# A change to a kernel

A Trainium2 kernel in raw Bass. Each change is traced through the code before it is run; then its result is given, and at the end why.

## The inputs

From the reference program:

~~~python
D_MODEL = 1024
BATCH = 1
SEQ = 256
DEPTH = 2
GRID_W = 64
CTX_LEN = 256
N_EVEN = (DEPTH + 1) // 2
N_ODD = DEPTH // 2
HEAD_DIM = 64
ATTN_HEADS = 8
KV_HEADS = 2
GQA_GROUP = ATTN_HEADS // KV_HEADS
WINDOW = 128
ATTN_BLOCK = 128
ROPE_BASE = 10000.0
GMLP_GROUPS = 8
GMLP_DIM = 64
CHUNK = 128
Q_W = ATTN_HEADS * HEAD_DIM
KV_W = KV_HEADS * HEAD_DIM
A_W = GMLP_GROUPS * GMLP_DIM
IN_W = Q_W + 2 * KV_W + 2 * A_W
MIX_W = Q_W + A_W
POOL_WINDOWS = (2, 4, 8, 16)
POOL_GROUPS = 4
POOL_DIM = D_MODEL // POOL_GROUPS
PEER_HEADS = 8
PEER_NKEYS = 128
PEER_EXPERTS = PEER_NKEYS * PEER_NKEYS
PEER_TOPK = 16
PEER_DKEY = 256
PEER_DHALF = PEER_DKEY // 2
PEER_BLOCK = 128
N_MOD = 6
EPS = 1e-6
N_HEADS = D_MODEL // HEAD_DIM
SB_HEADS = N_HEADS // 4
DIL_HEADS = N_HEADS - SB_HEADS
DIL_PATTERNS = ((128, 1), (512, 4), (2048, 16))
DIL_GROUP_HEADS = DIL_HEADS // len(DIL_PATTERNS)
OUT_WIDTH = (SB_HEADS + DIL_GROUP_HEADS) * HEAD_DIM
BLOCK = 128
N_BUCKETS = 32
D_FF = 2816
def setup_inputs(seed=0):
    out = dict(first_inputs(seed))
    for name, value in second_inputs(seed + 1).items():
        if name != "x":
            out[name + "_2"] = value
    return out
def setup_inputs(seed=0):
    import zlib
    import numpy as np
    out = dict(_drawn_inputs(seed))
    spreads = {}
    factors = {'norm1_g': 3.052,
     'attn_sink': 64.0,
     'gmlp_b_s': 4.895,
     'pool_scale': 5.198,
     'attn_q_norm_2': 8.0,
     'attn_k_norm_2': 8.0,
     'rw_w1_2': 8.0,
     'rw_w2_2': 8.0,
     'rw_a0_2': 2.88,
     'rw_a1_2': 3.211,
     'rw_a2_2': 3.201,
     'rw_kk_2': 28.752,
     'rw_lnx_b_2': 23.297,
     'rw_lnx_g_2': 2.943}
    for name, (base, spread) in spreads.items():
        noise = np.random.default_rng([zlib.crc32(name.encode()), seed]).standard_normal(out[name].shape)
        drawn = base * np.exp(spread * noise) if base else spread * noise
        out[name] = __import__('jax').numpy.asarray(drawn.astype(out[name].dtype))
    for name, factor in factors.items():
        out[name] = (out[name] * factor).astype(out[name].dtype)
    return out
~~~

## The kernel

This version passes the check below. Parts that the changes do not touch are left out, as marked.

~~~python
import numpy as np
import concourse.bass as bass
from concourse import mybir
F32 = mybir.dt.float32
U32 = mybir.dt.uint32
F32R = mybir.dt.float32r
ALU = mybir.AluOpType
ACT = mybir.ActivationFunctionType
AX = mybir.AxisListType.X
P = 128
SEQ = 256
NT = SEQ // P
# ... lines 13 to 17 left out
HD = 64
# ... lines 19 to 29 left out
BLK = 256
# ... lines 31 to 34 left out
RH = 16
C = 32
CH = P // C
# ... lines 38 to 82 left out
    half = N_BUCKETS // 2
# ... lines 84 to 98 left out
        self.sem, self.n = nc.alloc_semaphore(name), 0
    def up(self, ins, by=1):
        ins.then_inc(self.sem, by)
        self.n += by
        return self.n
class Kit:
    def __init__(self, nc, dram):
        self.nc, self.dram, self.counts, self.taken = nc, dram, {}, 0
        self.bank = [nc.alloc_psum_tensor(f"bank{i}", [P, 512], F32) for i in range(8)]
        self.step = {e: Count(nc, f"{e}_step") for e in ("dve", "act", "pool")}
# ... lines 109 to 115 left out
    def dve(self, ins):
        self.nc.vector.wait_ge(self.step["dve"].sem, self.step["dve"].up(ins))
    def act(self, ins):
        self.nc.scalar.wait_ge(self.step["act"].sem, self.step["act"].up(ins))
    def roots(self, act, jobs):
        ready, made = self.count("variance_ready"), self.count("root_made")
        for i, (dst, src) in enumerate(jobs):
# ... lines 123 to 128 left out
    def load(self, eng, dst, src, slow=False):
# ... lines 130 to 133 left out
        self.ring = nc.alloc_sbuf_tensor("weight_ring", [P, SLOTS, 2048], F32)
        self.landed = [nc.alloc_semaphore(f"block_landed{i}") for i in range(SLOTS)]
        self.multiplied = nc.alloc_semaphore("block_multiplied")
# ... lines 137 to 208 left out
def transpose_tokens_split(kit, src, hi, lo, kc=KD):
    jobs = []
    for T in range(NT):
# ... lines 212 to 215 left out
def transpose_tokens(kit, src, dstT, kc=KD):
    jobs = []
    for T in range(NT):
# ... lines 219 to 222 left out
def norm(kit, x, gain, shift, out, load=(), scale=None, ahead=None):
# ... lines 224 to 255 left out
def norm_split(kit, x, gain, scale, shift, out, hi, lo, g_row=None):
# ... lines 257 to 262 left out
    bank = lambda j: kit.bank[j][:, :].rearrange("p (n t) -> p n t", n=4)
# ... lines 264 to 306 left out
def linear_split(kit, src, nblocks, transposed, evacuate, on_dve=False, slots=2, extra=None, extra_evacuate=None,
# ... lines 308 to 313 left out
    with kit.sb("x_high", [P, KD, SEQ], F32R) as x_hi, kit.sb("x_low", [P, KD, SEQ], F32R) as x_lo, \
# ... lines 315 to 320 left out
        with nc.Block() as block:
# ... lines 322 to 339 left out
            def _(pe):
                for b in range(nblocks):
# ... lines 342 to 355 left out
                    for half in range(2):
                        o = kit.bank[b % 4][:, half * BLK:(half + 1) * BLK]
                        cols = slice(half * P, (half + 1) * P)
# ... lines 359 to 402 left out
def add_gated(kit, x, tmp, gate):
    nc = kit.nc
    def evacuate(b, bank):
        cols = slice(b * BLK, (b + 1) * BLK)
# ... lines 407 to 410 left out
def copy_out(kit, dst):
    def evacuate(b, bank):
        return kit.nc.scalar.copy(dst[:, :, b * BLK:(b + 1) * BLK], bank)
    return evacuate
class ModRows:
    def __init__(self, kit, dram):
        self.kit, self.dram = kit, dram
# ... lines 418 to 422 left out
        self.at = {"multiply": 0, "add": 0, "fetch": 0, "store": 0}
# ... lines 424 to 427 left out
    def stored_at(self, vector):
        assert self.vectors.index(vector) < self.at["store"]
        return 16 * self.at["store"]
# ... lines 431 to 437 left out
    def multiply(self, pe, n):
        for b in range(self.at["multiply"], self.at["multiply"] + n):
# ... lines 440 to 445 left out
        self.at["multiply"] += n
    def add(self, dve, n):
        for b in range(self.at["add"], self.at["add"] + n):
# ... lines 449 to 454 left out
        self.at["add"] += n
# ... lines 456 to 461 left out
    def store(self, sp, v):
        l, which = self.vectors[v]
# ... lines 464 to 466 left out
        self.at["store"] += 1
    def fetch(self, sp, n):
        for b in range(self.at["fetch"], self.at["fetch"] + n):
# ... lines 470 to 474 left out
        self.at["fetch"] += n
    def finish(self, sp):
        for v in range(self.at["store"], len(self.vectors)):
            self.store(sp, v)
def opening(kit, dram, rows, bias, xc, hcT, x_hi, x_lo):
# ... lines 480 to 490 left out
    with kit.sb("ss", [P, 3, 2 * NT]) as ss, kit.sb("junk", [P, D]) as junk, \
            kit.sb("first_rows", [P, 2, BLK]) as part, kit.sb("columns", [P, 5 * KD]) as cols, kit.sb("c_silu", [P, 2, KD]) as cs, \
# ... lines 493 to 498 left out
        def _(sp):
            cols_in.up(sp.dma_start(cols[:], dram["columns"]), 16)
# ... lines 501 to 508 left out
            for dst, _, src in bias:
                rows.biased.up(sp.dma_start(dst, src), 16)
            W.issue(sp, nb + SLOTS)
        @block.tensor
        def _(pe):
# ... lines 514 to 518 left out
            def column(v):
                pe.wait_ge(copied.sem, v + 1)
                pe.wait_ge(consts_in.sem, 16)
                for i in range(2):
                    mm = nc.tensor.matmul(kit.bank[6][:, 16 * v + 8 * i:16 * v + 8 * i + 8], part[:, v, i * P:(i + 1) * P],
# ... lines 524 to 547 left out
        def _(act):
            act.wait_ge(cols_in.sem, 16)
            siluced.up(nc.scalar.activation(cs[:].rearrange("p v k -> p (v k)"), cols[:, 0:2 * KD], ACT.Silu))
# ... lines 551 to 555 left out
            for j in range(4, 8):
                i, k = jobs[j]
                act.wait_ge(turned.sem, t0 + j + 1)
                out_c.up(nc.scalar.copy(hcT[:, k:k + 4, (i - NT) * P:(i - NT + 1) * P],
                                        kit.bank[j % 4][:, :].rearrange("p (n t) -> p n t", n=4)))
            for k in range(KD):
                act.wait_ge(shaped.sem, k + 1)
                high.up(nc.scalar.copy(x_hi[:, k, :], hT[:, k, :]))
# ... lines 564 to 567 left out
        def _(dve):
# ... lines 569 to 578 left out
            def part_copy(v):
                dve.wait_ge(multiplied, MOD_CHUNKS * (v + 1))
                copied.up(nc.vector.tensor_copy(part[:, v, :], kit.bank[4 + v][:, 0:BLK]))
# ... lines 582 to 599 left out
            for i in range(2):
                src = kit.bank[6][:, 0:32].rearrange("p (a i j v) -> p a i j v", a=2, i=2, j=4)[:, :, i]
                bias_col = cols[:, 2 * KD:4 * KD].rearrange("p (a j i) -> p a j i", a=2, i=2)[:, :, :, i]
# ... lines 603 to 605 left out
            kit.dve(nc.vector.scalar_tensor_tensor(out=gains[:], in0=sc[:, 1], scalar=1.0,
                                                   in1=cols[:, 4 * KD:5 * KD].unsqueeze(2).to_broadcast([P, KD, 2]),
# ... lines 608 to 618 left out
def attend(kit, units, PT, cat_bank, probs_of, values_of):
# ... lines 620 to 649 left out
    def act_side(act):
        for j, (u, a, cs, last) in enumerate(jobs):
# ... lines 652 to 654 left out
            copied.up(nc.scalar.copy(PT[:, j % 4, 0:len(cs), :], kit.bank[j % 4][:, 0:len(cs) * P].rearrange(
                "p (n t) -> p n t", n=len(cs))))
    return pe_side, act_side, m0 + len(jobs)
def window_attention(kit, dram, proj, kvc, cat, gmlp_parts, load, rows_):
# ... lines 659 to 663 left out
    with kit.sb("qT", [P, GQA, SEQ]) as qT, kit.sb("kT", [P, 2 * SEQ]) as kT, kit.sb("sink", [P, HEADS]) as sink:
        with kit.sb("rot", [P, NT, nqk * HD]) as rot, kit.sb("rot2", [P, NT, nqk * HD]) as rot2, \
                kit.sb("turned", [P, NT, nqk * HD]) as turned:
            with nc.Block() as block:
                @block.sync
                def _(sp):
                    kit.load(sp, sink[:], bcast(dram["attn_sink"], HEADS))
                    for dst, src in load:
                        kit.load(sp, dst, src, slow=True)
# ... lines 673 to 818 left out
def mixer(kit, dram, rows, bias):
    with kit.sb("proj", [P, NT, Q_W + 2 * KV_W + 2 * A_W]) as proj, kit.sb("kvc", [P, NT, 2 * KV_W]) as kvc:
        with kit.sb("hcT", [P, KD, SEQ]) as hcT:
            linear_split(kit, lambda hi, lo: opening(kit, dram, rows, bias, proj[:, :, 0:D], hcT, hi, lo), 7, False, copy_out(kit, proj),
                         extra=(Q_W // BLK, hcT), extra_evacuate=lambda bank: kit.nc.scalar.copy(kvc[:], bank),
# ... lines 824 to 827 left out
        linear_split(kit, kit.h, 4, False, add_gated(kit, kit.x, tmp, g1), on_dve=True, rows=rows,
                     rows_per_block=OUT_ROWS, rows_end=True,
                     gate=(g1[:], (0, 2), rows.row(0, 2)), load=[(vec[:, 0], None, bcast(dram["norm2_g"][0:1, :], D)),
                           (vec[:, 1], (0, 4), rows.row(0, 4)), (vec[:, 2], (0, 3), rows.row(0, 3)),
                           (vec[:, 3], (0, 5), rows.row(0, 5))])
def pooling(kit, dram, rows, vec):
# ... lines 834 to 840 left out
    with kit.sb("bands", [P, G, NT, SEQ]) as bands, kit.sb("pooledT", [P, KD, SEQ]) as pT, \
# ... lines 842 to 852 left out
        with nc.Block() as block:
# ... lines 854 to 891 left out
            def _(act):
                for g in range(DIL_GROUPS):
                    act.wait_ge(rowed.sem, 2 + g)
                    row_copied.up(nc.scalar.copy(bias_rows[:, g, :], kit.bank[4 + g][0:J, :]))
                for g in range(G):
                    act.wait_ge(pooled.sem, p0 + 2 * g + 2)
                    copied.up(nc.scalar.copy(pT[:, 2 * g:2 * g + 2, :], kit.bank[g][:, :].rearrange("p (a n) -> p a n", a=2)))
# ... lines 899 to 913 left out
def peer(kit, dram, layer, rows, vec):
# ... lines 915 to 934 left out
    with kit.sb("rows", [P, ROW_SLOTS, 2 * D]) as ring, kit.sb("x_high", [P, KD, SEQ], F32R) as x_hi, \
# ... lines 936 to 947 left out
        itop, pos, part = halves(places[:, 0]), tiles_of(places[:, 1, 0:32]), pairs(places[:, 2])
# ... lines 949 to 1040 left out
        def _(act):
            def make_high(hh):
# ... lines 1043 to 1045 left out
                high_made.up(nc.scalar.copy(w_high[:], W.ring[:, (b0 + hh) % SLOTS, :]))
            def take_query(hh):
# ... lines 1048 to 1050 left out
                emptied.up(nc.scalar.copy(qT, kit.bank[hh % 2][:, :].rearrange("p (s t) -> p s t", s=2)))
            def take_scores(hh):
# ... lines 1053 to 1055 left out
                copied.up(nc.scalar.copy(sc[:], kit.bank[2][:, :].rearrange("p (t s n) -> p t s n", t=NT, s=2)))
# ... lines 1057 to 1065 left out
            for j, (T, k) in enumerate(jobs):
                act.wait_ge(turned.sem, t0 + j + 1)
                high.up(nc.scalar.copy(place(x_hi, T, k), spread(j)))
# ... lines 1069 to 1104 left out
        def _(dve):
            step = kit.step["dve"]
# ... lines 1107 to 1111 left out
            def route(g):
# ... lines 1113 to 1115 left out
                for T in tiles:
                    dve.wait_ge(copied.sem, c0 + hh + 1)
                    top16s(kit, dve, [(top[:, T, s], itop[:, T, s], sc[:, T, s], spare[:, T, s], 0) for s in range(2)])
                    dve.wait_ge(step.sem, step.n)
# ... lines 1120 to 1122 left out
                for T in tiles:
                    made = step.up(nc.vector.tensor_tensor(
# ... lines 1125 to 1127 left out
                    dve.wait_ge(step.sem, step.n)
                    if T == tiles[-1]:
                        shifted.up(nc.vector.tensor_tensor(gate[:, a:b, hh * TOPK:(hh + 1) * TOPK], best[:, a:b],
                                                           best[:, a:b, 0:1].to_broadcast([P, n, TOPK]), ALU.subtract))
                        nc.vector.tensor_scalar(part[:, 0, a:b], pos[:, a:b], 4, None, ALU.logical_shift_right)
                        kit.dve(nc.vector.tensor_scalar(part[:, 1, a:b], pos[:, a:b], 15, None, ALU.bitwise_and))
                    yield
                kit.dve(nc.vector.tensor_copy(fpart[:, :, a:b], part[:, :, a:b]))
# ... lines 1136 to 1162 left out
            def finish(T):
                dve.wait_ge(summed.sem, su0 + total - TOPK * (NT - 1 - T))
                for half, bank in enumerate(sums(T)):
                    cols = slice(half * 512, (half + 1) * 512)
                    made = nc.vector.tensor_tensor(out[:, cols], bank[:, :], g2[:, cols], ALU.mult)
# ... lines 1168 to 1218 left out
def top16s(kit, dve, jobs):
    nc = kit.nc
    step = kit.step["dve"]
    last = [n for _, _, _, _, n in jobs]
    for stage in range(5):
        for j, (values, indices, data, spare, _) in enumerate(jobs):
            if last[j]:
                dve.wait_ge(step.sem, last[j])
# ... lines 1227 to 1236 left out
            last[j] = step.up(ins)
# ... lines 1238 to 1245 left out
def swiglu(kit, dram, layer, which):
# ... lines 1247 to 1259 left out
    with kit.sb("hT_high", [P, KD, SEQ], F32R) as hT, kit.sb("hT_low", [P, KD, SEQ], F32R) as hT_low, \
# ... lines 1261 to 1268 left out
        with nc.Block() as block:
# ... lines 1270 to 1324 left out
            def _(act):
                def make_high(b, reg=None):
# ... lines 1327 to 1330 left out
                    nc.scalar.copy(hi, w).then_inc(high_made.sem, 1)
# ... lines 1332 to 1396 left out
        transpose_tokens(kit, cat, hT, kc=4)
# ... lines 1398 to 1422 left out
def turn_and_attend(kit, proj, tT, cat, QK0, V0, bias):
    cols = [i * P for i in range(4)] + [QK0 + i * P for i in range(12)]
    jobs = []
    for T in range(NT):
        for c in range(0, 16, 4):
            jobs.append(([proj[:, T, cols[c + i]:cols[c + i] + P] for i in range(4)],
# ... lines 1429 to 1463 left out
def stick_breaking(kit, proj, tT, cat):
# ... lines 1465 to 1467 left out
        kit.count(n) for n in ("sb_scored", "sb_z", "sb_log", "sb_kept", "sb_after", "sb_logw", "sb_exped", "sb_ready",
                               "sb_mixed"))
    base = {c: c.n for c in (scored, zed, logged, kept, summed, logw, weighed, ready, mixed)}
    with kit.sb("z", [P, H, NT, SEQ]) as z, kit.sb("lg", [P, H, NT, SEQ]) as lg, kit.sb("lk", [P, H, NT, SEQ]) as lk, \
# ... lines 1472 to 1497 left out
        def _(act):
# ... lines 1499 to 1511 left out
            nc.scalar.copy(cat[:, :, 0:H * HD], kit.bank[0][:, :].rearrange("p (t n) -> p t n", t=NT))
# ... lines 1513 to 1589 left out
def load_only(kit, pairs):
    loaded = kit.count("loaded")
    l0 = loaded.n
    with kit.nc.Block() as block:
        @block.sync
        def _(sp):
            for dst, src in pairs:
                kit.load(sp, dst, src)
            sp.wait_ge(loaded.sem, l0 + 16 * len(pairs))
def vector_only(kit, body, roots=(), load=()):
    loaded = kit.count("loaded")
    l0 = loaded.n
    with kit.nc.Block() as block:
        @block.sync
        def _(sp):
            for dst, src in load:
                kit.load(sp, dst, src)
# ... lines 1607 to 1614 left out
def time_mix(kit, dram):
# ... lines 1616 to 1619 left out
    with sb("R", [P, NT, D]) as R, sb("K", [P, NT, D]) as K, sb("V", [P, NT, D]) as V, sb("A", [P, NT, D]) as A, \
            sb("KK", [P, NT, D]) as KK, sb("G", [P, NT, D]) as G, sb("bonus", [P, NT, RH]) as bonus, \
            sb("chunk_decay", [P, KD, NT, CH]) as PC:
        with sb("L", [P, NT, D]) as L, sb("mixT", [P, 6 * KD]) as mixT:
            mix = projections(kit, dram, R, K, V, A, L, mixT)
            with sb("ln", [P, 2, D]) as ln, sb("key_rows", [P, 3, D]) as rows, sb("chunk_table", [P, P + 2 * C]) as chunks:
                low_rank(kit, dram, mix, A, L, G, rows, chunks)
                wkv(kit, dram, R, K, V, A, KK, L, rows, chunks, ln, bonus, PC)
                finish_mix(kit, R, V, G, bonus, ln)
        mix_out(kit, R)
def project_mixes(kit, shift, mix, scratch, out):
# ... lines 1631 to 1637 left out
    with kit.sb("mix_high", [P, 2, KD, SEQ], F32R) as x_hi, kit.sb("mix_low", [P, 2, KD, SEQ], F32R) as x_lo, \
# ... lines 1639 to 1659 left out
        def _(act):
            for b in range(nb + slots):
                if b in split_before:
# ... lines 1663 to 1666 left out
                    mix_high.up(nc.scalar.copy(x_hi[:, m % 2], tmp[m % 2]))
                if b < nb:
# ... lines 1669 to 1671 left out
                    high_made.up(nc.scalar.copy(high[:, b % slots, :], W.ring[:, (b0 + b) % SLOTS, :]))
                if b >= slots:
                    e = b - slots
                    act.wait_ge(W.multiplied, b0 + e + 1)
                    emptied.up(nc.scalar.copy(out[e // per][:, :, e % per * BLK:(e % per + 1) * BLK],
# ... lines 1677 to 1690 left out
def projections(kit, dram, R, K, V, A, L, mixT):
# ... lines 1692 to 1699 left out
    def mix(i, dst):
        for k in range(KD):
            ins = nc.vector.scalar_tensor_tensor(out=dst[:, k], in0=xx[:, k], scalar=mixT[:, i * KD + k:i * KD + k + 1],
                                                 in1=hT[:, k], op0=ALU.mult, op1=ALU.add)
        return ins
    project_mixes(kit, shift, mix, (L, A), (R, K, V))
    return mix
def low_rank(kit, dram, mix, A, L, G, rows, chunks):
# ... lines 1708 to 1710 left out
    with kit.sb("mixed", [P, 3, KD, SEQ]) as xm:
        with kit.sb("w1", [P, KD, 64]) as w1, kit.sb("a1", [P, KD, 64]) as a1, kit.sb("g1", [P, KD, 160]) as g1, \
# ... lines 1713 to 1726 left out
            with nc.Block() as block:
# ... lines 1728 to 1746 left out
                def _(act):
# ... lines 1748 to 1751 left out
                    for n, dst in enumerate((L, A)):
                        act.wait_ge(biased.sem, z0 + 4 * n + 4)
                        nc.scalar.activation(dst[:], dst[:], ACT.Sigmoid)
                    for q in range(4):
                        act.wait_ge(outer.sem, o0 + 8 + q + 1)
                        nc.scalar.copy(G[:, q // 2, q % 2 * 512:(q % 2 + 1) * 512], kit.bank[4 + q][:, :])
                @block.vector
                def _(dve):
                    for n, (dst, row) in enumerate(((L, w0), (A, a0))):
                        for q in range(4):
                            T, cols = q // 2, slice(q % 2 * 512, (q % 2 + 1) * 512)
                            dve.wait_ge(outer.sem, o0 + 4 * n + q + 1)
                            biased.up(nc.vector.tensor_tensor(dst[:, T, cols], kit.bank[(4 if n == 0 else 0) + q][:, :],
                                                              row[:, cols], ALU.add))
# ... lines 1766 to 1769 left out
def wkv(kit, dram, R, K, V, A, KK, L, rows, chunks, ln, bonus, PC):
    nc, W = kit.nc, kit.weights
    CT, NS, HALF = NT * CH, NT * RH, 8 * HD
    rate = float(np.exp(-0.5))
    chunk = lambda c: slice(c * C, (c + 1) * C)
    other = lambda c: chunk(c + 1 - c % 2 * 2)
    pair = lambda c: slice(c // 2 * 2 * C, c // 2 * 2 * C + 2 * C)
    side = lambda hh: slice(hh % 2 * HD, (hh % 2 + 1) * HD)
    cols = lambda hh: slice(hh * HD, (hh + 1) * HD)
    at_u = lambda c: slice(c % 2 * C, c % 2 * C + C)
    at_y = lambda c: slice((1 - c % 2) * C, (1 - c % 2) * C + C)
    by_tile = lambda a: a.rearrange("p (t n) -> p t n", t=NT)
    slot = lambda i: W.ring[:, i, :]
    up, down, before, rest = (by_tile(slot(i)) for i in range(4))
    Kd, Ad, Q, WU = L, up, up, rest
    KV = W.ring[:, 1:3, :].rearrange("p s (c n) -> p (s c) n", c=4)
    XT, terms = (slot(4)[:, i * C * C:(i + 1) * C * C].rearrange("p (j t) -> p j t", j=C) for i in range(2))
    sy = slot(5)[:, 0:C * C].rearrange("p (j t) -> p j t", j=C)
    inv = slot(5)[:, C * C:2 * C * C].rearrange("p (u t) -> p u t", t=C)
    KT0, BT0 = (kit.hT[:].rearrange("p a n -> p (a n)")[:, i * D:(i + 1) * D].rearrange("p (a n) -> p a n", n=P) for i in range(2))
    GV = kit.h
# ... lines 1791 to 1797 left out
    parted = kit.count("state_decayed")
    k_state, a_state, bonus_read, weighed = (kit.count(n) for n in ("k_state", "a_state", "bonus_products", "bonus_weighed"))
    within, within_out, kv, kv_out = (kit.count(n) for n in ("within_made", "within_copied", "kv_made", "kv_copied"))
    made, made_act, made_dve = kit.count("w_made"), kit.count("w_copied_act"), kit.count("w_copied_dve")
    read, filled, written, grown, shown = (kit.count(n) for n in ("state_read", "u_filled", "state_products", "state_grown", "state_shown"))
    shared, drained, first_done = kit.count("u_shared"), kit.count("shares_drained"), kit.count("first_tile_done")
    r0, m0 = ready.n, rooted.n
    with kit.sb("arT", [P, NT, 2 * KD, 4, C]) as arT, kit.sb("turned_keys", [P, 2, KD, P]) as turned1, \
            kit.sb("gram_a", [P, NS, 2 * C]) as GA, kit.sb("gram_k", [P, NS, 2 * C]) as GK, kit.sb("state", [P, KD, HD]) as S, \
            kit.sb("state_part", [P, KD, HD]) as part, kit.sb("key_norms", [P, 2, NS]) as rs, nc.Block() as block:
        BT, KT = (BT0, turned1[:, 0]), (KT0, turned1[:, 1])
        Y = by_tile(GK[:].rearrange("p u t -> p (u t)"))
        squares = by_tile(GK[:].rearrange("p u t -> p (u t)"))
# ... lines 1811 to 1814 left out
        flipped = lambda b: kit.bank[b][:, :].rearrange("p (t j) -> p j t", j=C)
        w1_part = lambda T, c: arT[:, T, c // 2::2, c % 2 * 3, :]
        by_pair = lambda c: kit.bank[c][:, 0:KD * C].rearrange("p (k t) -> p k t", t=C)
        spread = lambda bank: kit.bank[bank][:, :].rearrange("p (x f t) -> p x f t", f=2, t=C)
        plain = lambda bank: kit.bank[bank][:, :].rearrange("p (n t) -> p n t", n=4)
        in_group = lambda a, g, i: a.rearrange("p (b i d) -> p b i d", i=2, d=HD)[:, 4 * g:4 * g + 4, i]
        quarter = lambda a, q: a[:, q // 2, q % 2 * 512:(q % 2 + 1) * 512]
        steps = [(n, n // CH, n % CH) for n in range(CT)]
        @block.sync
        def _(sp):
# ... lines 1825 to 1828 left out
            sp.wait_ge(grown.sem, 2 * (CT - 1))
            W.issue(sp, W.used + SLOTS)
        @block.tensor
        def _(pe):
# ... lines 1833 to 1840 left out
            for k in range(KD):
                for T in range(NT):
                    n = (k * NT + T) * CH
                    mm = nc.tensor.matmul(kit.bank[4][:, n:n + CH], L[:, T, k * P:(k + 1) * P], kit.ends, start=True, stop=True)
            summed.up(mm)
            pe.wait_ge(exped.sem, 16)
            def turn(src):
                for t in range(C):
                    for c in range(CH):
                        mm = nc.tensor.matmul(kit.bank[4 + t // 16][chunk(c), t % 16 * C:(t % 16 + 1) * C], src(c, t),
                                              kit.ident[chunk(c), chunk(c)], start=True, stop=True, tile_position=(c * C, c * C))
                    if t % 16 == 15:
                        turned_s.up(mm)
            for j, (name, T) in enumerate(jobs):
# ... lines 1855 to 1864 left out
                if name == "kk":
                    pe.wait_ge(placed.sem, 2 * j + 2)
                    for hh in range(RH):
                        for c in range(CH):
                            mm = nc.tensor.matmul(kit.bank[2 * T + hh % 2][chunk(c), hh // 2 * 2 * C:(hh // 2 + 1) * 2 * C],
                                                  BT[T][side(hh), hh // 2, chunk(c)], block_of(T, hh, c), start=True, stop=True)
                        if hh // 2 == KD - 1:
                            grams_a.up(mm)
                if (name, T) == ("k", 0):
                    pe.wait_ge(masked_a.sem, 2 * NT)
                    turn(lambda c, t: GA[chunk(c), :, c % 2 * C + t])
                if name == "k":
                    pe.wait_ge(placed.sem, 2 * j + 2)
                    pe.wait_ge(masked_a.sem, 2 * T + 2)
                    for hh in range(RH):
                        for c in range(CH):
                            mm = nc.tensor.matmul(kit.bank[2 * T + hh % 2][chunk(c), hh // 2 * 2 * C:(hh // 2 + 1) * 2 * C],
                                                  KT[T][side(hh), hh // 2, chunk(c)], block_of(T, hh, c), start=True, stop=True)
                        if hh // 2 == KD - 1:
                            grams_k.up(mm)
            for T in range(NT):
# ... lines 1886 to 1902 stand in the diff
                        mm = nc.tensor.matmul(kit.bank[b][side(hh), hh // 2 * HD:(hh // 2 + 1) * HD], K[chunk(c), T, cols(hh)],
                                              V[chunk(c), T, cols(hh)], start=True, stop=True, tile_position=(c * C, hh % 2 * HD))
                kv.up(mm)
            def w2(T, b):
                for half in range(2):
                    for hh in range(8 * half, 8 * half + 8):
                        for c in range(CH):
                            mm = nc.tensor.matmul(kit.bank[b + half][chunk(c), hh % 8 * HD:(hh % 8 + 1) * HD],
                                                  inv[chunk(c), T * RH + hh, :], Q[chunk(c), T, cols(hh)], start=True, stop=True,
                                                  tile_position=(c * C, c * C))
                    made.up(mm)
            def w1(T, chunks_of, b):
                for hh in range(RH):
                    for i, c in enumerate(chunks_of):
                        mm = nc.tensor.matmul(kit.bank[b + i][side(hh), hh // 2 * C:(hh // 2 + 1) * C], KK[chunk(c), T, cols(hh)],
                                              inv[chunk(c), T * RH + hh, :], start=True, stop=True,
                                              tile_position=(c * C, hh % 2 * HD))
                made.up(mm)
            def write(T, c):
                for g in range(2):
                    if (T, c) == (0, 0):
                        pe.wait_ge((made_act, made_dve)[g].sem, 1)
                    else:
                        pe.wait_ge(filled.sem, 4 * (T * CH + c - 1) + 2 * g + 2)
                    for hh in range(8 * g, 8 * g + 8):
                        mm = nc.tensor.matmul(kit.bank[4 + g][side(hh), hh % 8 // 2 * HD:(hh % 8 // 2 + 1) * HD], A[chunk(c), T, cols(hh)],
                                              WU[chunk(c), T, cols(hh)], start=True, stop=True, tile_position=(c * C, hh % 2 * HD))
                    written.up(mm)
            def share(T, half, chunks_of):
                for hh in range(8 * half, 8 * half + 8):
                    for c in chunks_of:
                        mm = nc.tensor.matmul(kit.bank[6 + half][chunk(c), hh % 8 * HD:(hh % 8 + 1) * HD],
                                              GA[chunk(c), T * RH + hh, at_y(c)], WU[chunk(c), T, cols(hh)],
                                              start=True, stop=True, tile_position=(c * C, c * C))
                shared.up(mm)
            pe.wait_ge(kv_out.sem, CT)
            pe.wait_ge(solved.sem, 1)
            turn(lambda c, t: XT[chunk(c), :, t])
# ... lines 1941 to 1943 left out
            w1(0, range(CH), 0)
            pe.wait_ge(a_state.sem, NT)
            write(0, 0)
            for n, T, c in steps[1:]:
# ... lines 1948 to 1950 left out
                if n == CH:
                    pe.wait_ge(made_act.sem, 5)
                    pe.wait_ge(made_dve.sem, 5)
                if n == CH + 2:
                    pe.wait_ge(made_act.sem, 6)
                    pe.wait_ge(made_dve.sem, 6)
                for g in range(2):
# ... lines 1958 to 1960 left out
                    for hh in range(8 * g, 8 * g + 8):
                        mm = nc.tensor.matmul(kit.bank[2 * g + hh % 2][pair(c), hh % 8 // 2 * HD:(hh % 8 // 2 + 1) * HD],
                                              block_of(T, hh, c), S[side(hh), hh // 2, :], start=True, stop=True)
                    read.up(mm)
# ... lines 1965 to 1970 left out
                if n == CH:
                    pe.wait_ge(made_act.sem, 6)
                    pe.wait_ge(made_dve.sem, 6)
                if n in (CH, CH + 1):
                    share(0, n - CH, range(CH))
                if n < CT - 1:
                    write(T, c)
            pe.wait_ge(drained.sem, 2)
            for half in range(2):
                share(1, half, range(CH - 1))
            pe.wait_ge(filled.sem, 4 * (CT - 1))
            c = CH - 1
            for hh in range(RH):
                mm = nc.tensor.matmul(kit.bank[4][chunk(hh % 4), hh // 4 * HD:(hh // 4 + 1) * HD], GA[chunk(c), RH + hh, at_y(c)],
                                      WU[chunk(c), 1, cols(hh)], start=True, stop=True, tile_position=(c * C, hh % 4 * C))
            shared.up(mm)
        @block.scalar
        def _(act):
            def exps(dst, bank, sign, first):
                for q in range(4):
                    act.wait_ge(summed.sem, first + q)
                    exped.up(nc.scalar.activation(quarter(dst, q), kit.bank[bank + q][:, :], ACT.Exp, scale=sign * rate))
            exps(up, 0, -1.0, 1)
            for T in range(NT):
                act.wait_ge(raw.sem, T + 1)
                squared.up(nc.scalar.activation(squares[:, T], KK[:, T], ACT.Square))
            exps(down, 0, 1.0, 1)
            exps(before, 4, -1.0, 5)
            act.wait_ge(ready.sem, m0 + 1)
            rooted.up(nc.scalar.activation(rs[:, 1], rs[:, 1], ACT.Sqrt))
            exps(rest, 0, -1.0, 9)
            act.wait_ge(summed.sem, 13)
            exped.up(nc.scalar.activation(PC[:].rearrange("p k t c -> p (k t c)"), kit.bank[4][:, 0:KD * CT], ACT.Exp, scale=-rate))
            for j, (name, T) in enumerate(jobs):
                for half in range(2):
                    t, k = 2 * j + half, 4 * half
                    act.wait_ge(turned.sem, t + 1)
                    if name in ("r", "kk"):
                        dst, src = (r_part if name == "r" else a_part)(T, k), spread(6 + t % 2)
                    else:
                        dst, src = (KT if name == "k" else BT)[T][:, k:k + 4], plain(6 + t % 2)
                    placed.up(nc.scalar.copy(dst, src))
                if (name, T) == ("k", 0):
# ... lines 2014 to 2025 stand in the diff
            act.wait_ge(turned_s.sem, 3)
            in_act.up(nc.scalar.copy(inv[:, :, 0:16], flipped(4)))
            act.wait_ge(a_state.sem, NT)
            def evacuate(n, dst, src):
                act.wait_ge(made.sem, n)
                made_act.up(nc.scalar.copy(dst, src))
            evacuate(1, WU[:, 0, 0:HALF], kit.bank[6][:, :])
            for c in (0, 2):
# ... lines 2034 to 2040 stand in the diff
                    parted.up(ins)
                if n == 1:
                    evacuate(4, WU[:, 1, 0:HALF], kit.bank[6][:, :])
                if n in (2, 3):
                    evacuate(4 + n, w1_part(1, 2 * n - 4), by_pair(6))
                for g in range(2):
                    act.wait_ge(read.sem, 2 * (n - 1) + g + 1)
                    for i in range(2):
                        shown.up(nc.scalar.copy(in_group(Y[chunk(c), T], g, i),
                                                kit.bank[2 * g + i][other(c), 0:4 * HD].rearrange("p (b d) -> p b d", d=HD)))
                if n in (CH, CH + 1):
                    i = n - CH
                    act.wait_ge(shared.sem, i + 1)
                    drained.up(nc.scalar.copy(KV[:, i], kit.bank[6 + i][:, :]))
        @block.vector
        def _(dve):
            step, add, mul = kit.dve, ALU.add, ALU.mult
            tt, stt = nc.vector.tensor_tensor, nc.vector.scalar_tensor_tensor
            for T in range(NT):
                raw.up(tt(KK[:, T], K[:, T], rows[:, 0], mul))
            for T in range(NT):
                step(stt(out=kit.h[:, T], in0=A[:, T], scalar=-1.0, in1=rows[:, 1], op0=add, op1=mul))
                step(stt(out=K[:, T], in0=kit.h[:, T], scalar=1.0, in1=K[:, T], op0=add, op1=mul))
            for T in range(NT):
                dve.wait_ge(squared.sem, T + 1)
                ins = nc.vector.tensor_reduce(rs[:, 0, T * RH:(T + 1) * RH], heads(squares[:, T]), AX, add)
            step(ins)
            ready.up(nc.vector.tensor_scalar(rs[:, 1], rs[:, 0], 1e-24, None, ALU.max))
            for T in range(NT):
                dve.wait_ge(exped.sem, 2 * T + 2)
                r_scaled.up(tt(R[:, T], R[:, T], up[:, T], mul))
            dve.wait_ge(rooted.sem, m0 + 1)
            step(nc.vector.reciprocal(rs[:, 1], rs[:, 1]))
            for T in range(NT):
                step(tt(heads(KK[:, T]), heads(KK[:, T]), wide(rs[:, 1, T * RH:(T + 1) * RH]), mul))
                step(tt(A[:, T], A[:, T], KK[:, T], mul))
                dve.wait_ge(exped.sem, 6 + 2 * T)
                a_scaled.up(tt(Ad[:, T], A[:, T], down[:, T], mul))
# ... lines 2079 to 2081 left out
                k_scaled.up(tt(Kd[:, T], K[:, T], down[:, T], mul))
            def mask(G, grams, masked, T):
                for i in range(2):
                    dve.wait_ge(grams.sem, 2 * T + i + 1)
                    masked.up(tt(G[:, T * RH + i:(T + 1) * RH:2, :], kit.bank[2 * T + i][:, :].rearrange("p (a t) -> p a t", t=2 * C),
                                 chunks[:, P:].unsqueeze(1).to_broadcast([P, KD, 2 * C]), mul))
            for T in range(NT):
                mask(GA, grams_a, masked_a, T)
            for T in range(NT):
                dve.wait_ge(exped.sem, 14 + 2 * T)
                dve.wait_ge(k_scaled.sem, NT)
                k_state.up(tt(K[:, T], K[:, T], rest[:, T], mul))
# ... lines 2094 to 2098 left out
            for i in range(C - 1):
                n, later = C - 1 - i, XT[:, 0:i + 1, i + 1:]
                step(tt(terms[:, 0:i + 1, 0:n], XT[:, 0:i + 1, i].unsqueeze(2).to_broadcast([P, i + 1, n]),
                        sy[:, i, i + 1:].unsqueeze(1).to_broadcast([P, i + 1, n]), mul))
                ins = tt(later, later, terms[:, 0:i + 1, 0:n], add)
                if n > 1:
                    step(ins)
                else:
                    solved.up(ins)
                if i in (4, 10):
                    mask(GK, grams_k, masked_k, i // 10)
            for T in range(NT):
                a_state.up(tt(A[:, T], A[:, T], rest[:, T], mul))
            dve.wait_ge(turned_s.sem, 4)
            in_dve.up(nc.vector.tensor_copy(inv[:, :, 16:], flipped(5)))
            dve.wait_ge(a_state.sem, NT)
            def evacuate(n, dst, src):
                dve.wait_ge(made.sem, n)
                made_dve.up(nc.vector.tensor_copy(dst, src))
            def grow(n):
                for g in range(2):
                    dve.wait_ge(written.sem, 2 * n + g + 1)
                    grown.up(tt(S[:, 4 * g:4 * g + 4], KVp[:, n, 4 * g:4 * g + 4],
                                kit.bank[4 + g][:, 0:4 * HD].rearrange("p (a v) -> p a v", v=HD), add))
            KVp = KV.rearrange("p n (a v) -> p n a v", v=HD)
            evacuate(2, WU[:, 0, HALF:], kit.bank[7][:, :])
            for c in (1, 3):
                evacuate(3, w1_part(0, c), by_pair(c))
            dve.wait_ge(kv_out.sem, CT)
# ... lines 2128 to 2142 stand in the diff
                    evacuate(4 + n, w1_part(1, 2 * n - 3), by_pair(7))
                if n < CT - 1:
                    grow(n)
                if n in (CH - 1, CH):
                    T = n - CH + 1
                    dve.wait_ge(weighed.sem, T + 1)
                    nc.vector.tensor_reduce(bonus[:, T], heads(rows[:, T]), AX, add)
                if n == CH + 1:
                    dve.wait_ge(shown.sem, 4 * (CH - 1))
                    dve.wait_ge(bonus_read.sem, 2)
                    step(tt(R[:, 0], Y[:, 0], GV[:, 0], add))
                if n == CH + 2:
                    dve.wait_ge(drained.sem, 2)
                    first_done.up(tt(R[:, 0], R[:, 0], KV[:, 0:2].rearrange("p c n -> p (c n)"), add))
            dve.wait_ge(shown.sem, 4 * (CT - 1))
            step(tt(R[:, 1], Y[:, 1], GV[:, 1], add))
            for i in range(2):
                h = slice(i * HALF, (i + 1) * HALF)
                dve.wait_ge(shared.sem, 3 + i)
                most = slice(0, (CH - 1) * C)
                tt(R[most, 1, h], R[most, 1, h], kit.bank[6 + i][most, :], add)
            dve.wait_ge(shared.sem, 5)
            for i in range(4):
                last = R[chunk(CH - 1), 1].rearrange("p (a i d) -> p a i d", i=4, d=HD)[:, :, i]
                tt(last, last, kit.bank[4][chunk(i), 0:4 * HD].rearrange("p (a d) -> p a d", d=HD), add)
        @block.gpsimd
        def _(pool):
# ... lines 2170 to 2176 stand in the diff
            for T in range(NT):
                bonus_read.up(nc.gpsimd.tensor_tensor(rows[:, T], R[:, T], Kd[:, T], ALU.mult))
                pool.wait_ge(bonus_read.sem, T + 1)
                weighed.up(nc.gpsimd.tensor_tensor(rows[:, T], rows[:, T], rows[:, 2], ALU.mult))
def finish_mix(kit, R, V, G, bonus, ln):
    nc = kit.nc
    with kit.sb("sq", [P, D]) as sq, kit.sb("st", [P, 4, RH]) as st:
        def body(dve):
            for T in range(NT):
                y, v = R[:, T], V[:, T]
                kit.dve(nc.vector.tensor_reduce(st[:, 0], heads(y), AX, ALU.add))
                kit.dve(nc.vector.tensor_scalar(st[:, 0], st[:, 0], 1.0 / HD, None, ALU.mult))
                kit.dve(nc.vector.tensor_tensor(heads(y), heads(y), wide(st[:, 0]), ALU.subtract))
                kit.dve(nc.vector.tensor_tensor(sq[:], y, y, ALU.mult))
                kit.dve(nc.vector.tensor_reduce(st[:, 1], heads(sq[:]), AX, ALU.add))
                kit.rsqrt(dve, nc.vector.tensor_scalar(st[:, 2], st[:, 1], 1.0 / HD, GN_EPS, ALU.mult, ALU.add), st[:, 3], st[:, 3])
                kit.dve(nc.vector.tensor_tensor(heads(y), heads(y), wide(st[:, 3]), ALU.mult))
                if T == 0:
                    dve.wait_ge(kit.count("ln_landed").sem, 32)
# ... lines 2196 to 2200 left out
        vector_only(kit, body, roots=[(st[:, 3], st[:, 2])] * NT)
def mix_out(kit, R):
    nc = kit.nc
    def add(b, bank):
        c = slice(b * BLK, (b + 1) * BLK)
        return nc.vector.tensor_tensor(kit.x[:, :, c], kit.x[:, :, c], bank, ALU.add)
    linear_split(kit, R, 4, False, add, on_dve=True)
# ... lines 2208 to 2224 left out
def build(nc, dram, out):
    kit = Kit(nc, dram)
    kit.x = nc.alloc_sbuf_tensor("x_res", [P, NT, D], F32)
    kit.h = nc.alloc_sbuf_tensor("h", [P, NT, D], F32)
    kit.hT = nc.alloc_sbuf_tensor("hT", [P, KD, SEQ], F32)
    kit.ones = nc.alloc_sbuf_tensor("ones", [P, P], F32)
    kit.zeros = nc.alloc_sbuf_tensor("zeros", [1, 512], F32)
    kit.eps = nc.alloc_sbuf_tensor("eps", [P, 1], F32)[:]
    kit.spare = nc.alloc_sbuf_tensor("spare8", [P, 8], F32)
    kit.consts = nc.alloc_sbuf_tensor("const_table", [P, sum(n for _, n in CONST_PARTS)], F32)
    at = {}
    o = 0
    for name, n in CONST_PARTS:
        at[name] = kit.consts[:, o:o + n]
        o += n
    kit.pick = at["pick"]
    kit.ident, kit.after, kit.lt, kit.le, kit.ends, kit.iota16 = (at[n] for n in ("ident", "after", "lt", "le", "ends", "iota16"))
    kit.strict = at["strict"].rearrange("p (t n) -> p t n", t=NT)
    kit.window = at["window"].rearrange("p (t n) -> p t n", t=NT)
    kit.cos = at["cos"].rearrange("p (t n) -> p t n", t=NT)
    kit.sin = at["sin"].rearrange("p (t n) -> p t n", t=NT)
    kit.weights = Weights(kit)
# ... lines 2247 to 2320 left out
~~~

## The check

Each version is built for the chip and then run in the instruction-level simulator with its race detector on. The run must end, and the outputs must be finite and agree with the reference within bounds. A version can fail by a data race, a semaphore race, a deadlock, NaN or inf, wrong values, a read of memory that it has not written, or a refusal by the build. The simulator fills memory that was never written with NaN and refuses most reads of bytes that still belong to an earlier tile. The race detector takes semaphore waits and drains, with what follows from them, as order. Queue order serves between TensorE's matmuls and transposes, except in the row-tile case below; on another engine it does not order a compute instruction's write after an earlier compute instruction's read, whatever the distance. It also counts as data races, when nothing orders them, two engines on one PSUM bank and 32-partition quadrant, reads included; two matmuls from different row tiles of one tiling mode into one bank and quadrant; and two Pool instructions in which different Q7 cores both read or both write the same 16 partitions, the cores being counted from each operand's start partition. A wait on an engine's compute instruction covers its earlier compute instructions. Most reads of SBUF or PSUM bytes last written under another tensor's name are refused, padding included.

## Change 1, to the kernel above

~~~diff
--- before.py
+++ after.py
@@ -1886,17 +1886,17 @@
                 pe.wait_ge(masked_k.sem, 2 * T + 2)
                 if T == 0:
                     pe.wait_ge(placed.sem, 2 * len(jobs))
-                for half in range(2):
-                    for hh in range(8 * half, 8 * half + 8):
-                        for c in range(CH):
-                            b = (4 if T == 0 else 0) + c % 2 * 2 + half
-                            mm = nc.tensor.matmul(kit.bank[b][pair(c), hh % 8 * HD:(hh % 8 + 1) * HD], GK[chunk(c), T * RH + hh, :],
-                                                  V[chunk(c), T, cols(hh)], start=True, stop=True,
-                                                  tile_position=(c * C, c // 2 * 2 * C))
-                    within.up(mm)
+                for i, at in enumerate((at_u, at_y)):
+                    for half in range(2):
+                        for hh in range(8 * half, 8 * half + 8):
+                            for c in range(CH):
+                                mm = nc.tensor.matmul(kit.bank[(4 if T == 0 else 0) + 2 * i + half][chunk(c), hh % 8 * HD:(hh % 8 + 1) * HD],
+                                                      GK[chunk(c), T * RH + hh, at(c)], V[chunk(c), T, cols(hh)],
+                                                      start=True, stop=True, tile_position=(c * C, c * C))
+                        within.up(mm)
             for T in range(NT):
                 pe.wait_ge(k_state.sem, T + 1)
-                pe.wait_ge(within_out.sem, 16 * (T + 1))
+                pe.wait_ge(within_out.sem, 4 * (T + 1))
                 for hh in range(RH):
                     for c in range(CH):
                         b = 4 + c if T == 0 else c
@@ -2014,12 +2014,11 @@
                     act.wait_ge(turned_s.sem, 1)
                     in_act.up(nc.scalar.copy(sy[:, :, 0:16], flipped(4)))
             for T in range(NT):
-                for half in range(2):
-                    act.wait_ge(within.sem, 2 * T + half + 1)
-                    for c in range(CH):
-                        bank = kit.bank[(4 if T == 0 else 0) + c % 2 * 2 + half]
-                        within_out.up(nc.scalar.copy(Q[chunk(c), T, half * HALF:(half + 1) * HALF], bank[chunk(c), :]))
-                        within_out.up(nc.scalar.copy(GV[chunk(c), T, half * HALF:(half + 1) * HALF], bank[other(c), :]))
+                for i, dst in enumerate((Q, GV)):
+                    for half in range(2):
+                        act.wait_ge(within.sem, 4 * T + 2 * i + half + 1)
+                        within_out.up(nc.scalar.copy(dst[:, T, half * HALF:(half + 1) * HALF],
+                                                     kit.bank[(4 if T == 0 else 0) + 2 * i + half][:, :]))
             for n, T, c in steps:
                 act.wait_ge(kv.sem, T + 1)
                 kv_out.up(nc.scalar.copy(KV[:, n], kit.bank[4 + n if T == 0 else n - CH][:, :]))
@@ -2034,7 +2033,7 @@
                 evacuate(3, w1_part(0, c), by_pair(c))
             act.wait_ge(cleared.sem, 3)
             for n, T, c in steps[1:]:
-                for g in range(2):
+                for g in range(2 if n < CT - 1 else 0):
                     act.wait_ge(grown.sem, 2 * n - 1 + g)
                     for k in range(4 * g, 4 * g + 4):
                         ins = nc.scalar.activation(part[:, k], S[:, k], ACT.Copy, scale=PC[:, k, T, c:c + 1])
@@ -2128,15 +2127,16 @@
             grow(0)
             for n, T, c in steps[1:]:
                 for g in range(2):
-                    dve.wait_ge(parted.sem, 2 * (n - 1) + g + 1)
-                    a = slice(4 * g, 4 * g + 4)
-                    ins = tt(KVp[:, n, a], KVp[:, n, a], part[:, a], add)
-                step(ins)
-                for g in range(2):
                     dve.wait_ge(read.sem, 2 * (n - 1) + g + 1)
                     for i in range(2):
                         rows_of = in_group(WU[chunk(c), T], g, i)
                         filled.up(tt(rows_of, kit.bank[2 * g + i][chunk(c), 0:4 * HD].rearrange("p (b d) -> p b d", d=HD), rows_of, add))
+                if n < CT - 1:
+                    for g in range(2):
+                        dve.wait_ge(parted.sem, 2 * (n - 1) + g + 1)
+                        a = slice(4 * g, 4 * g + 4)
+                        ins = tt(KVp[:, n, a], KVp[:, n, a], part[:, a], add)
+                    step(ins)
                 if n == 1:
                     evacuate(5, WU[:, 1, HALF:], kit.bank[7][:, :])
                 if n in (2, 3):
@@ -2170,7 +2170,7 @@
             cleared.up(nc.gpsimd.memset(XT, 0.0))
             pool.wait_ge(cleared.sem, 1)
             cleared.up(nc.gpsimd.memset(slot(4)[:, 0:C * C:C + 1], 1.0))
-            pool.wait_ge(within_out.sem, 16 * NT)
+            pool.wait_ge(within_out.sem, 4 * NT)
             cleared.up(nc.gpsimd.memset(Y[chunk(0), 0, :], 0.0))
             pool.wait_ge(a_state.sem, NT)
             pool.wait_ge(k_scaled.sem, NT)
~~~

### Trace

1. The diff, hunk by hunk.
 - PE `within` loop: the 64-row outputs per chunk become two passes (`at_u`, `at_y`) into `chunk(c)`. Banks are `(4 if T == 0 else 0) + 2 * i + half`, tile `(c*C, c*C)`, and `within` gets four ups per T instead of two. The PE wait on `within_out` goes from 16 to 4 per T.
 - ScalarE: sixteen partial copies per T become four whole-bank copies into `Q` and `GV`.
 - ScalarE: `parted` work is skipped at n = CT-1 = 7.
 - VectorE: the `filled` adds move ahead of the `KVp += part` adds, which are also skipped at n = 7.
 - Pool: the wait becomes `4 * NT`.

2. Are the values the same? The old output rows 0..31 of `pair(c)` came from GK columns 0:32 and rows 32..63 from 32:64.
 - For c = 0, `chunk(c)` got columns 0:32, and `at_u(0)` is 0:32. For c = 1, `chunk(1)` got columns 32:64, and `at_u(1)` is 32:64.
 - `other(c)` got the remaining half, which is `at_y(c)`, and was copied into `GV[chunk(c)]`.
 - The new pass i = 0 goes to `Q` and i = 1 goes to `GV`, both on rows `chunk(c)`. The values agree.

3. Are the new matmuls legal? lhsT is 32x32 at partitions 32c, rhs is 32x64 at 32c, and out is 32 rows at 32c.
 - Row and column tile are both 32c, which is the shape `w2` already has with the same `tile_position`. The Trainium skill's TensorE page requires the tile position to match the start partitions, and it does.
 - Columns `hh % 8 * HD` run 0..511, one bank.
 - All four quadrants and 512 columns are written before a whole-bank copy, so no unwritten byte is read.

4. Do different row tiles meet in one bank and quadrant? In bank 4 (T = 0, i = 0, half = 0), quadrant c is written by row tile c only. The same holds for banks 5, 6, 7 and 0..3.
 - Prior contents: banks 6 and 7 held turned blocks, drained by the `placed` wait of `2 * len(jobs)`. Bank 4 and 5 `turn` outputs used tile (c, c), the same row tile per quadrant.
 - Banks 0..3 held key grams, and `masked_k` >= 4 for T = 1 covers their readers.
 - Following contents: `kv` writes the banks that ScalarE's `within_out` copies read, so it must be separated from those copies. It waits `within_out` 4 at T = 0 and 8 at T = 1, after all four copies of that T. Separated.

5. Do the counters agree? For T = 0, ScalarE waits 1, 2, 3, 4; for T = 1 it waits 5, 6, 7, 8. PE ups after each (i, half): 1..4, 5..8.
 - Wait 1 means bank 4 is complete while PE fills bank 5, so there is no bank conflict. Wait 3 means bank 6.
 - `within_out` ends at 8, which is what Pool and the second PE wait ask for. No printed wait still asks for 16 or 32.

6. Can Pool's `memset(Y[chunk(0), 0, :])` overwrite GK, since Y is a view of GK, while PE still reads it? `within_out` 8 follows `within` 8, which is the last `within` matmul. The readers are done.

7. Do whole writes of `Q` (= `up` = `Ad`) or `GV` (= `kit.h`) hit a late reader? `Ad` is read by the turning matmuls before `placed` reaches its end, and PE passes that wait before the first `within` matmul. VectorE's uses of `up` and `kit.h` precede `masked_k` on that engine, which PE also awaits. Each copy follows `within`, so both are ordered.

8. VectorE at n = 1: `filled` now comes before any `parted` wait and before the `step`. Does it read `WU[chunk(1), 0]` unordered?
 - Group 0 was written by ScalarE's `evacuate(1, WU[:, 0, 0:HALF], ...)`. One old cover was `parted`, which is gone ahead of the read.
 - The remaining wait in this trip is `read` >= 1. PE raises it after `write(0, 0)`, whose g = 0 branch waited `made_act` 1, so ScalarE's write is ordered through PE.
 - Group 1 was written by VectorE itself in `evacuate(2, ...)`. The Trainium skill's VectorE page says a same-engine read after write is not safe by queue alone. The g = 1 branch waited `made_dve` 1 before that `read`, so the dependency passes through a semaphore. Covered.

9. The same question at T = 1. At n = 4, PE waits `made_act` 5 and `made_dve` 5 before its reads. The ScalarE count runs 1, 3 (two w1 parts), 4 (`evacuate(4)` into WU), 5, so 5 includes it. On VectorE, `evacuate(5)` is the fourth up, also included. VectorE then waits `read` 7 and 8. Ordered for n = 4..7.

10. The state update in the new order, middle trip n = 3: `filled` 9..12, then `parted` 5 and 6, two adds on `KVp[:, 3]`, `step(ins)`, the evacuation, then `grow(3)`.
 - `grow` reads `KVp[:, 3]` after the step wait.
 - It writes `S` after `parted` 6 (ScalarE's read of S) and `read` 6 (PE's read of S).
 - ScalarE at n = 4 rewrites `part` after waiting `grown` 7 and 8; both ups follow the adds on VectorE. No overwrite is loose.

11. Last trip n = 7. `grown` reaches 14 (n = 0..6), `parted` reaches 12, and VectorE's last `parted` wait is 2*5+2 = 12 at n = 6. There was no `grow(7)`, so the dropped sum in `KVp[:, 7]` had no reader. VectorE does `filled` 25..28 after `read` 13 and 14. PE's last wait, `4 * (CT - 1)` = 28, is met.

12. Can the reorder make a cycle? `filled` now depends on less. ScalarE's `parted(n)` needs only `grown` of n-1 and its own earlier work. `grow(n)` needs `written(n)`, which needs `filled(n)`, already issued. The evacuations keep their place after `filled`. No cycle appears.

13. Bank overlap in the moved part: VectorE reads banks 0..3 at `chunk(c)` while ScalarE reads the same banks at `other(c)`. The quadrants differ, which the PSUM page allows. PE's next `read` comes after `write(T, c)` waited all four `filled` of n. For the `shown` side, the PE lines are left out and unchanged.

14. Sync: `grown` 14 is still met. Its other waits before `W.issue` are left out. After `grown` 14 the printed code still uses slots 1 and 2 in `first_done` and slot 3 in the last shares. The change only removes an access to slot 2 there, so nothing new is exposed.

15. Weighing: values, counts and tiles agree, and no wait is left beyond its final count. The riskiest access is VectorE's n = 1 read of `WU`, closed by `pe.wait_ge((made_act, made_dve)[g].sem, 1)` ahead of `read.up(mm)`. The residue is left-out lines that might name `within_out` or `parted`. The forecast is that the version passes.

Verdict before the run: it passes the check (chance of passing: 88 in 100).

### Result

The version passed the check. It also gave the right result on a Trainium2 chip.

## Why change 1 passed

A near version failed with a data race:

~~~text
RaceCondition: Single-core race (core 0)
WRITE(weight_ring) without proper synchronization with prior op WRITE(weight_ring) which is DVE instruction #2662, but this WRITE is only synchronized with DVE instructions through #2661. The current op is SDMA packets on HWDGE queue of SP (qSPDynamicHW) engines 0,1,2,3,4,5,6,7,8,9,10,11,12,13,14,15 (#269 on engine 0).
Prior Instruction I-20416 : DVE TensorTensor wait:S[state_decayed]>=13 out=[dt.float32@weight_ring_set+5632:[[12288, 128], [1, 256]]] in=[dt.float32@weight_ring_set+5632:[[12288, 128], [1, 256]], dt.float32@state_part_163_set:[[512, 128], [1, 256]]] op=AluOpType.add 
[cut]
~~~

From that version to this one:

~~~diff
--- before.py
+++ after.py
@@ -2034,5 +2034,5 @@
             act.wait_ge(cleared.sem, 3)
             for n, T, c in steps[1:]:
-                for g in range(2):
+                for g in range(2 if n < CT - 1 else 0):
                     act.wait_ge(grown.sem, 2 * n - 1 + g)
                     for k in range(4 * g, 4 * g + 4):
@@ -2132,9 +2132,10 @@
                         rows_of = in_group(WU[chunk(c), T], g, i)
                         filled.up(tt(rows_of, kit.bank[2 * g + i][chunk(c), 0:4 * HD].rearrange("p (b d) -> p b d", d=HD), rows_of, add))
-                for g in range(2):
-                    dve.wait_ge(parted.sem, 2 * (n - 1) + g + 1)
-                    a = slice(4 * g, 4 * g + 4)
-                    ins = tt(KVp[:, n, a], KVp[:, n, a], part[:, a], add)
-                step(ins)
+                if n < CT - 1:
+                    for g in range(2):
+                        dve.wait_ge(parted.sem, 2 * (n - 1) + g + 1)
+                        a = slice(4 * g, 4 * g + 4)
+                        ins = tt(KVp[:, n, a], KVp[:, n, a], part[:, a], add)
+                    step(ins)
                 if n == 1:
                     evacuate(5, WU[:, 1, HALF:], kit.bank[7][:, :])
~~~

The easiest break is the end of the state update, where weight loads refill a ring that VectorE still uses. `KV` is `W.ring[:, 1:3, :]` with eight rows of 512, so `KVp[:, 7]` lies at 2 * 2048 + 3 * 512 = 5632, the offset in the message. The wait for `state_decayed` 13 is 2 * 6 + 1: n = 7, g = 0.

`sp.wait_ge(grown.sem, 2 * (CT - 1))` asks for 14, reached in `grow(6)`, ahead of that add in queue order. Some further order carried the load through instruction #2661; the add is #2662. Likely #2661 is the last `filled` add of n = 7. The line carrying that order to SP is not printed.

In the passing kernel before the change, the same add stood ahead of the `filled` adds. Since a wait on an engine's compute instruction covers its earlier compute instructions, that order likely protected it. The near version moved the add behind `filled` and left it uncovered.

`if n < CT - 1:` removes the add, and `range(2 if n < CT - 1 else 0)` removes the `part` work feeding it. Nothing printed reads that sum: `grow(7)` is not called, and `first_done` reads only `KV[:, 0:2]`. The rule is the checker's, in its statement and the message.

The trace in hindsight. The forecast was right. Steps 11 and 14 decided it: the sum in `KVp[:, 7]` had no reader, and dropping it only removes an access to slot 2 ahead of the loads.

Step 14 is false in "slots 1 and 2 in `first_done`". `KV[:, 0:2]` is two rows of 512 at the start of slot 1, and slot 2 holds rows 4 to 7.

Step 14 also rested on the left-out Sync lines. It did not see that the old place of the add, ahead of `filled`, was likely what kept it safe.

The pass settles the doubt about left-out users of `within_out` and `parted`, and that the remaining ring accesses are ordered for the checker. The separate chip run gave the right result.

To carry over. When an access to a recycled buffer is moved behind the instruction whose increment others wait on, check whether the refill's order still reaches it on the last trip, or whether that last access is needed at all.
